# A change to a kernel

A Trainium2 kernel in raw Bass. Each change is traced through the code before it is run; then its result is given, and at the end why.

## The inputs

From the reference program:

~~~python
D_MODEL = 1024
BATCH = 1
SEQ = 256
DEPTH = 2
HEAD_DIM = 64
N_MIX_HEADS = D_MODEL // HEAD_DIM
A_Q_HEADS = N_MIX_HEADS // 2
A_KV_HEADS = 2
B_Q_HEADS = N_MIX_HEADS - A_Q_HEADS
B_KV_HEADS = 2
MIX_WIDTH = (A_Q_HEADS + B_Q_HEADS) * HEAD_DIM
QA_W = A_Q_HEADS * HEAD_DIM
KVA_W = A_KV_HEADS * HEAD_DIM
QB_W = B_Q_HEADS * HEAD_DIM
KVB_W = B_KV_HEADS * HEAD_DIM
IN_WIDTH = QA_W + 2 * KVA_W + QB_W + 2 * KVB_W
SPLITS = [QA_W, QA_W + KVA_W, QA_W + 2 * KVA_W, QA_W + 2 * KVA_W + QB_W,
          QA_W + 2 * KVA_W + QB_W + KVB_W]
BLOCK = 128
WINDOW = 128
GRID_W = 64
ROPE_THETA = 10000.0
ROPE_FREQS = HEAD_DIM // 4
PEER_HEADS = 8
PEER_NKEYS = 128
PEER_EXPERTS = PEER_NKEYS * PEER_NKEYS
PEER_DKEY = 256
PEER_TOPK = 16
PEER_CHUNK = 128
DEEPNORM_ALPHA = (2.0 * DEPTH) ** 0.25
DEEPNORM_BETA = (8.0 * DEPTH) ** -0.25
LN_EPS = 1e-5
RMS_EPS = 1e-6
NEG_INF = -1e30
DEPTH_2 = 1
CTX_LEN = 256
H_RET = 4
RET_DK = 128
RET_DV = 128
RET_W = H_RET * RET_DV
H_GDN = 4
def setup_inputs(seed=0):
    out = dict(first_inputs(seed))
    for name, value in second_inputs(seed + 1).items():
        if name != "x":
            out[name + "_2"] = value
    return out
def setup_inputs(seed=0):
    import zlib
    import numpy as np
    out = dict(_drawn_inputs(seed))
    spreads = {}
    factors = {'qn_g': 5.567,
     'kn_g': 4.302,
     'sink': 8.0,
     'gn_a_g': 3.649,
     'gn_b_g': 3.804,
     'norm_mix_post_2': 4.389,
     'norm_ffn_post_2': 6.248,
     'ret_gn_w_2': 5.081,
     'gdn_norm_w_2': 3.755}
    for name, (base, spread) in spreads.items():
        noise = np.random.default_rng([zlib.crc32(name.encode()), seed]).standard_normal(out[name].shape)
        drawn = base * np.exp(spread * noise) if base else spread * noise
        out[name] = jnp.asarray(drawn.astype(out[name].dtype))
    for name, factor in factors.items():
        out[name] = (out[name] * factor).astype(out[name].dtype)
    return out
~~~

## The kernel

This version passes the check below. Parts that the changes do not touch are left out, as marked.

~~~python
import concourse.bass as bass
from concourse import mybir
from contextlib import ExitStack
from itertools import chain
P = 128
ALU = mybir.AluOpType
ACT = mybir.ActivationFunctionType
F32 = mybir.dt.float32
U32 = mybir.dt.uint32
AX = mybir.AxisListType.X
T, D, NC_ = 256, 1024, 2
LAYERS = 2
# ... lines 13 to 32 left out
class Engine:
    def __init__(self, e, sem, at):
        self.e, self.sem, self.at, self.n, self.seen = e, sem, at, 0, {}
    def wait_ge(self, sem, value):
        if value and self.seen.get(sem.num, 0) < value:
            self.seen[sem.num] = value
            self.e.wait_ge(sem, value)
    def done(self, ins, *names):
        ins.then_inc(self.sem, 1)
        self.n += 1
        self.tell(*names)
    def tell(self, *names):
        for name in names:
            self.at.put(name, self.sem, self.n)
class Vector(Engine):
    def tt(self, o, a, b, op, *names, chain=True):
        if chain:
            self.wait_ge(self.sem, self.n)
        self.done(self.e.tensor_tensor(o, a, b, op), *names)
    def ts(self, o, a, s1, s2, op0, op1, *names, chain=True):
        if chain:
# ... lines 54 to 58 left out
    def stt(self, o, a, s, b, op0, op1, *names, chain=True):
        if chain:
# ... lines 61 to 80 left out
    def replace8(self, o, m, a, x, *names, chain=True):
        if chain:
            self.wait_ge(self.sem, self.n)
        self.done(self.e.match_replace(out=o, in_to_replace=m, in_values=a, imm_value=x), *names)
class Scalar(Engine):
    def act(self, o, a, f, *names, chain=True, **k):
        if chain:
# ... lines 88 to 118 left out
def together(*gens):
    gens = list(gens)
    while gens:
        for g in list(gens):
            if next(g, together) is together:
                gens.remove(g)
        if gens:
            yield
def run(*gens):
    for _ in together(*gens):
        pass
# ... lines 130 to 136 stand in the diff
ROUTE_PIECES, EXP_AT, WEIGHTS_AT = 24, 50, 54
# ... lines 138 to 145 stand in the diff
class Side:
    def __init__(self, x, ar, o, t, rows, convs, convs2=()):
        def v(name, n, form, **k):
            return ar(o[name], 1024 * n).rearrange(form, **k)
        self.x, self.tag, self.ar, self.t = x, "x" if x else "ctx", ar, t
        self.row_blocks, self.conv_blocks, self.conv_blocks2 = rows, convs, convs2
        self.Rk, self.Rv = (v(n, 1, "p (c n) -> p c n", c=2) for n in ("Rk", "Rv"))
# ... lines 153 to 197 left out
def build(nc, d, out):
    import numpy as np
    ctx = ExitStack()
    with ctx:
        def sb(name, n, dt=F32):
            return ctx.enter_context(nc.sbuf_tensor(name, [P, n], dt))
        def sem(name):
            return ctx.enter_context(nc.semaphore(name))
# ... lines 206 to 209 left out
        gath_sems = [sem(f"gather{i}_landed") for i in range(GATHERS)]
# ... lines 211 to 217 left out
        flag = ctx.enter_context(nc.sbuf_tensor("flag", [P, 1], U32))
        h_sb = sb("h", 2048)
        hT_sb = sb("hT", 2048)
        ring = sb("ring", RING * 1024)
# ... lines 222 to 227 left out
        banks = [ctx.enter_context(nc.psum_tensor(f"ps{i}", [P, 512], F32)) for i in range(8)]
# ... lines 229 to 243 left out
        def ar(o, n):
            assert o + n <= ARENA
            return arena[:, o:o + n]
        def R(i, k):
            return ring[:, i * 1024:(i + k) * 1024]
# ... lines 249 to 255 left out
        gsm = [[sm(4) for _ in range(3)] for _ in range(2)]
# ... lines 257 to 263 left out
        nm = smalls["norm_cols"]
        rd = smalls["ret_decay"]
        at = Counts()
        S4 = ar(20480, 2048).rearrange("p (s n) -> p s n", s=4)
        ctx_side = Side(False, ar, {"Rk": 9600, "Rv": 10624, "GG": 11648, "GkT": 13696}, 16768,
# ... lines 269 to 284 stand in the diff
                      [(1, "Gv", 8, 8)])
        moe_side = MoeSide(ar, modT, iu)
        def piece(wave, *which):
# ... lines 288 to 294 stand in the diff
                if old:
                    pe.wait_ge(*at("out", *old))
# ... lines 297 to 312 left out
            def rows_mm(tag, xT, w, n, *ready, nk=8, woff=0, wstride=512, grain=8, among=range(8)):
# ... lines 314 to 326 left out
                pe.tell(("used", *tag))
# ... lines 328 to 334 left out
            def attention(l):
# ... lines 336 to 344 left out
                for i in range(3):
                    pe.wait_ge(*at("loaded", "w_in", l, i))
                    for c in range(2):
# ... lines 348 to 350 left out
                        for k in range(8):
                            t = pe.mm(b[:, :], hT[:, k, c * P:(c + 1) * P], R(4 * i, 4)[:, k * 512:(k + 1) * 512],
                                      k == 0, k == 7)
                        pe.done(t, ("ps", "proj", l, i, c))
                    pe.tell(("used", "w_in", l, i))
# ... lines 356 to 407 left out
                for c in range(2):
# ... lines 409 to 414 left out
                    for i in range(2):
                        pe.wait_ge(*at("loaded", "w_o", l, i))
                        b = fresh("wo", l, c, i)
                        for k in range(8):
                            t = pe.mm(b[:, :], hT[:, k, c * P:(c + 1) * P], R(12 + 4 * i, 4)[:, k * 512:(k + 1) * 512],
                                      k == 0, k == 7)
                        pe.done(t, ("ps", "wo", l, c, i))
                        if c == 1:
                            pe.tell(("used", "w_o", l, i))
            def peer(l, background):
                qT = ar(14720, 4096).rearrange("p (m t) -> p m t", m=16)
                keys = R(12, 2)
# ... lines 427 to 432 left out
                def queries(i, c):
                    b = fresh("q", l, i, c)
                    pe.wait_ge(*at("loaded", "wq", l, i))
                    for k0 in (0, 4):
                        pe.wait_ge(*at("out", "hT", s, c, k0))
                    for m in range(4):
                        for k in range(8):
                            t = pe.mm(b[:, m * P:(m + 1) * P], R(WQ_AT[i], 4)[:, k * 512 + m * P:k * 512 + (m + 1) * P],
                                      hT[:, k, c * P:(c + 1) * P], k == 0, k == 7)
                    pe.done(t, ("ps", "q", l, i, c))
                    if c == 1:
                        pe.tell(("used", "wq", l, i))
                def scores(c, hf):
                    for j in (2 * hf, 2 * hf + 1):
                        b = fresh("s", l, c, j)
                        pe.wait_ge(*at("loaded", "keys", l))
                        pe.wait_ge(*at("out", "q", l, j, c))
                        for m in range(4):
                            hp = 4 * j + m
                            t = pe.mm(b[:, m * P:(m + 1) * P], qT[:, hp, c * P:(c + 1) * P], keys[:, hp * P:(hp + 1) * P])
                        pe.done(t, ("ps", "s", l, c, j))
                    pe.tell(("used", "keys", l))
                def weighted_sum(n, two):
# ... lines 456 to 460 left out
                    pe.done(t, ("used", "gather", l, n))
                    if k == 127:
                        pe.tell(("ps", "acc", l, c, 0), ("ps", "acc", l, c, 1))
# ... lines 464 to 472 left out
                for n in range(256):
                    if n % 128 == 0:
                        two = [fresh("acc", l, n // 128, x, among=SUMS[n // 128]) for x in range(2)]
# ... lines 476 to 479 left out
            def modulation(i0, i1):
                def columns(i):
                    b = fresh("mod columns", i, among=OTHERS)
# ... lines 483 to 486 left out
                for i in range(i0, i1):
                    if i > i0:
                        columns(i - 1)
                    b = fresh("mod", i, among=OTHERS)
                    pe.wait_ge(*at("loaded", "w_mod", i))
                    pe.wait_ge(*at("silu"))
                    for k in range(8):
# ... lines 494 to 499 stand in the diff
            def row_features(s, xT, among, *ready):
                for name, i, area in s.row_blocks:
                    yield from rows_mm((s.tag, name), xT, R(area, 4), 512, ("loaded", s.tag, name), *ready,
# ... lines 503 to 505 left out
                for name, X in (("Rk", s.Rk), ("Rq", s.Rq)):
# ... lines 507 to 514 left out
            def conv_features(s, xT, kinds, at_, among, *ready):
                cvv = s.T(at_ + 2, 2).rearrange("p (m t) -> p m t", m=4)
                for a, name, area, f0 in kinds:
                    w = R(area, 4)
                    yield
                    for m0 in (0, 2):
                        b = fresh(s.tag, name, m0, among=among)
                        pe.wait_ge(*at("loaded", s.tag, name))
                        for r in ready:
                            pe.wait_ge(*at(*r))
                        for m in (m0, m0 + 1):
                            for k in range(8):
                                t = pe.mm(b[:, (m - m0) * 256:(m - m0) * 256 + 256],
                                          w[:, k * 512 + m * P:k * 512 + (m + 1) * P], xT[:, k, :], k == 0, k == 7)
                        pe.done(t, ("ps", s.tag, name, m0))
                        yield
                    pe.tell(("used", s.tag, name))
                    for _ in range(3):
                        yield
                    for c in range(2):
                        b = fresh(s.tag, name, "t", c, among=among)
                        pe.wait_ge(*at("silu", s.tag, name))
                        turn4(b, lambda m: cvv[:, m, c * P:(c + 1) * P], 0, s.tag, name, "t", c)
                        yield
                    if a != 1:
                        yield from turn_pairs((s.tag, name, "T"), lambda c, k, a=a: s.GG[:, a, c, k * P:(k + 1) * P], 4,
                                              ("unit", s.tag, name, 0), ("unit", s.tag, name, 1), among=among)
            def gdn_chunk(s, dr, c, TT, among):
                tri = C("triF") if dr == 0 else C("triB")
                GR, Dm, DT, Am, AT, Xm, XT, Pm, U, WT, kk, vn, qe = TT
# ... lines 545 to 553 left out
                for cc in range(2):
                    pe.wait_ge(*at("out", s.tag, "Gk", "T", cc, 0))
# ... lines 556 to 601 left out
            def ret_chunk(s, dr, c, kd, qe, among):
                S = S4[:, dr, :]
                ck = slice(c * P, (c + 1) * P)
                g = (s.tag, "ret", dr, c)
                if s.x:
                    b = fresh(*g, "O", among=among)
                    pe.wait_ge(*at(*g, "qe"))
                    heads_mm(b, lambda sl, hd: [(qe[:, sl], S[:, sl])], ("ps", *g, "O"))
                    yield
                    if dr == 0:
                        b = fresh(*g, "kq", among=among)
                        for cc in range(2):
                            pe.wait_ge(*at("out", s.tag, "RkT", cc, 0))
                            pe.wait_ge(*at("out", s.tag, "RqT", cc, 0))
                        heads_mm(b, lambda sl, hd: [(s.RkT[:, hd, ck], s.RqT[:, hd, ck])], ("ps", *g, "kq"))
                        yield
                        b = fresh(*g, "o", among=among)
                        pe.wait_ge(*at("out", *g, "kq"))
                        heads_mm(b, lambda sl, hd: [(kd[:, sl], s.Rv[:, c, sl])], ("ps", *g, "o"))
                        yield
                b = fresh(*g, "S", among=among)
                pe.wait_ge(*at(*g, "kd"))
                pe.wait_ge(*at("out", s.tag, "Rv", c))
                heads_mm(b, lambda sl, hd: [(kd[:, sl], s.Rv[:, c, sl])], ("ps", *g, "S"))
                yield
            def context_rows():
                s = ctx_side
                xn = s.T(0, 4).rearrange("p (c n) -> p c n", c=2)
                for _ in range(3):
                    yield
                yield from turn_pairs(("hcT",), lambda c, k: xn[:, c, k * P:(k + 1) * P], 8, ("hc", 0), ("hc", 1),
                                      among=OTHERS)
                ready = [("out", "hcT", c, k0) for c in range(2) for k0 in (0, 4)]
                yield from row_features(s, hcT, OTHERS, *ready)
                yield from gate_columns(s, hcT, OTHERS)
# ... lines 637 to 647 stand in the diff
                run(turn_pairs(("hxT",), lambda c, k: xn[:, c, k * P:(k + 1) * P], 8, ("hx", 0), ("hx", 1)))
                ready = [("out", "hxT", c, k0) for c in range(2) for k0 in (0, 4)]
                run(row_features(s, hT, (0, 1), *ready), conv_features(s, hT, s.conv_blocks, 0, (2, 3), *ready),
                    conv_features(s, hT, s.conv_blocks2, 8, (4, 5), *ready), gate_columns(s, hT, (6, 7), *ready), idle(4))
                lane_b = R(0, 7)
                def gdn_lane(dr, TT, among):
                    for c in ((0, 1) if dr == 0 else (1, 0)):
                        yield from gdn_chunk(s, dr, c, TT, among)
                def ret_lane():
                    for dr, cs_ in ((0, (0, 1)), (1, (1, 0))):
                        for c in cs_:
                            yield from ret_chunk(s, dr, c, s.T(13), s.T(14), (6,))
                def gates():
                    for i in range(6):
                        for c in range(2):
# ... lines 663 to 665 left out
                            for k in range(8):
                                t = pe.mm(b[:, :], hT[:, k, c * P:(c + 1) * P], R(13, 4)[:, k * 512:(k + 1) * 512],
# ... lines 668 to 671 left out
                        pe.tell(("used", "gate", i))
# ... lines 673 to 679 left out
                for r, area in ((0, 0), (1, 13)):
                    for i in range(2):
                        run(rows_mm(("merge", r, i), yT[:, r * 4:r * 4 + 4, :], R(area, 4), 512, ("loaded", "merge", r),
# ... lines 683 to 685 left out
                for i, area in ((0, 7), (1, 0)):
                    run(rows_mm(("mo", i), hT, R(area, 4), 512, ("loaded", "w_o2", i), *ready))
# ... lines 688 to 698 left out
            def moe():
                m = moe_side
                ready = [("out", "h2T", c, k0) for c in range(2) for k0 in (0, 4)]
                run(rows_mm(("router",), hT, R(19, 1), 64, ("loaded", "router"), *ready, wstride=64))
                for f in range(4):
# ... lines 704 to 706 left out
                    for k in range(8):
                        t = pe.mm(b[:, (f % 2) * 256:(f % 2 + 1) * 256], R(12, 4)[:, k * 512 + f * P:k * 512 + (f + 1) * P],
# ... lines 709 to 728 left out
                for c in range(2):
                    for n in range(2):
                        b = fresh("ysh", c, n)
                        for f in range(2):
                            t = pe.mm(b[:, :], hv[:, f, c * P:(c + 1) * P],
                                      R(16, 2)[:, f * 1024 + n * 512:f * 1024 + n * 512 + 512], f == 0, f == 1)
# ... lines 735 to 846 left out
        def vector_program(v):
# ... lines 848 to 899 left out
            def attention(l):
# ... lines 901 to 945 left out
                def lane(br, c):
                    n = 2 * c + 1 - br
                    return ar(8192 + 2048 * n, 2048), *(ar(19712 + 24 * n + 8 * i, 8) for i in range(3))
# ... lines 949 to 1023 left out
            def peer(l, background):
# ... lines 1025 to 1076 left out
                def finish(c):
# ... lines 1078 to 1081 left out
                    yield from layer_norm_parts(2 * l + 2, (c,), R(14, 1), R(15, 1), (("ln2", l, 0), ("ln2", l, 1)))
# ... lines 1083 to 1104 left out
                    pass
                v.tell(("used", "ln2", l))
            def modulation(i0, i1):
# ... lines 1108 to 1113 stand in the diff
                    v.tt(modT[:, part], pv[:, :, 0], smalls["b_mod"][:, part], ALU.add, ("out", "mod columns", i))
                    if i < 4:
                        v.tt(cmT[:, part], pv[:, :, 1], smalls["b_mod"][:, part], ALU.add, ("out", "mod columns", i))
# ... lines 1117 to 1138 left out
            def row_features(s):
# ... lines 1140 to 1147 left out
                for name, X, XT in (("Rk", s.Rk, s.RkT), ("Rq", s.Rq, s.RqT)):
# ... lines 1149 to 1170 left out
            def conv_features(s, kinds, at_, lane):
                cw = smalls["conv"].rearrange("p (j f) -> p j f", j=3)
                raw, cv, scr2 = s.T(at_, 2), s.T(at_ + 2, 2), s.T(at_ + 4, 1)
                ss, rs = sc8["css" + lane][:, 0:4], sc8["crs" + lane][:, 0:4]
                rw = raw.rearrange("p (m t) -> p m t", m=4)
                cvv = cv.rearrange("p (m t) -> p m t", m=4)
                for a, name, area, f0 in kinds:
                    for _ in range(3):
                        yield
                    for m in range(4):
# ... lines 1181 to 1186 left out
                        if m == 3:
                            v.tell(("conv", s.tag, name))
# ... lines 1189 to 1217 left out
            def gdn_chunk(s, dr, c, TT, smalls3):
# ... lines 1219 to 1239 left out
                last = heads(GR, 4)[:, :, end:end + 1].rearrange("p h x -> p (h x)")
# ... lines 1241 to 1265 left out
                Gk, Gv = s.GG[:, 0, c, :], s.GG[:, 1, c, :]
                rv, rk, kt = Dm, Am, Xm
                v.tt(heads(rv, 4), heads(Gv, 4), bc(bec, 2, P), ALU.mult)
                v.tt(heads(rk, 4), heads(Gk, 4), bc(bec, 2, P), ALU.mult)
                v.tt(heads(rk, 4), heads(rk, 4), bc(gc, 2, P), ALU.mult, (*g, "rk"))
                v.tt(heads(kt, 4), heads(Gk, 4), bc(ekt, 2, P), ALU.mult)
# ... lines 1272 to 1284 left out
                if s.x:
                    O = s.Ogdn[:, c, :]
# ... lines 1287 to 1290 left out
                v.tt(S, S, tile_of(*g, "S")[:, :], ALU.add, ("out", *g, "S"))
            def ret_chunk(s, dr, c, kd, qe, Dret):
                S = S4[:, dr, :]
                ck = slice(c * P, (c + 1) * P)
                g = (s.tag, "ret", dr, c)
                if s.x:
                    v.wait_ge(*at(*g, "exp"))
                    v.tt(heads(qe, 4), heads(qe, 4), s.RqT[:, :, ck], ALU.mult, (*g, "qe"))
                    yield
                    O = s.Oret[:, c, :]
                    v.wait_ge(*at("ps", *g, "O"))
                    v.tt(O, O, tile_of(*g, "O")[:, :], ALU.add, ("out", *g, "O"))
                    if dr == 0:
                        yield
                        v.wait_ge(*at("ps", *g, "kq"))
                        v.tt(kd, Dret, tile_of(*g, "kq")[:, :], ALU.mult, ("out", *g, "kq"))
                        yield
                        v.wait_ge(*at("ps", *g, "o"))
                        v.tt(O, O, tile_of(*g, "o")[:, :], ALU.add, ("out", *g, "o"))
                v.wait_ge(*at("decays"))
                v.wait_ge(*at("out", s.tag, "Rk", c))
                v.tt(heads(kd, 4), heads(s.Rk[:, c, :], 4), bc(dec[:, 4 * dr:4 * dr + 4], 2, P), ALU.mult, (*g, "kd"))
                yield
                v.wait_ge(*at("ps", *g, "S"))
                v.tt(heads(S, 4), heads(S, 4), bc(cd[:, 4 * dr:4 * dr + 4], 2, P), ALU.mult)
                v.tt(S, S, tile_of(*g, "S")[:, :], ALU.add, ("out", *g, "S"))
            def context_rows():
                s = ctx_side
                v.fill(ar(20480, 2048), 0.0)
                xn = s.T(0, 4).rearrange("p (c n) -> p c n", c=2)
                yield
                yield
                rms("hc", xn, ctx_rows, sc8["css"], sc8["crs"])
                yield
                yield from turned_affine(hcT, ("hcT",), gsc, cmT)
                yield from row_features(s)
                yield from gate_columns(s)
# ... lines 1328 to 1339 stand in the diff
                xn = s.T(0, 4).rearrange("p (c n) -> p c n", c=2)
                rms("hx", xn, h, st["ss"], st["rs"])
                run(turned_affine(hT, ("hxT",), gsx, modT))
                run(row_features(s), conv_features(s, s.conv_blocks, 0, ""), conv_features(s, s.conv_blocks2, 8, "2"),
                    gate_columns(s), ret_matrix(s.T(15), s.T(14)[:, 0:P], s.T(14)[:, P:2 * P]))
                lane_b = R(0, 7)
                gt = R(7, 4).rearrange("p (c n) -> p c n", c=2)
                rg = R(11, 1).rearrange("p (c n) -> p c n", c=2)
                gz = R(12, 1).rearrange("p (c n) -> p c n", c=2)
                for name in ("Rk", "Rv", "Rq", "Gk", "Gv", "Gq"):
                    v.wait_ge(*at("used", s.tag, name))
                def gdn_lane(dr, TT):
                    for c in ((0, 1) if dr == 0 else (1, 0)):
                        yield from gdn_chunk(s, dr, c, TT, gsm[dr])
                def ret_lane():
                    for dr, cs_ in ((0, (0, 1)), (1, (1, 0))):
                        for c in cs_:
                            yield from ret_chunk(s, dr, c, s.T(13), s.T(14), s.T(15))
# ... lines 1358 to 1368 left out
                v.tell(("used", "lane_b"))
# ... lines 1370 to 1372 left out
                nw = R(17, 1)
                def out_norm(kind, c, y, g, o, mean, n):
# ... lines 1375 to 1380 left out
                    v.tell(("y in", kind, c))
# ... lines 1382 to 1411 left out
                add_gated("mix", mo, modT[:, 16:24], ar(7168, 1024), ar(8192, 2048).rearrange("p (c n) -> p c n", c=2),
                          R(18, 1))
# ... lines 1414 to 1629 left out
        def scalar_program(a):
# ... lines 1631 to 1657 left out
            def squares(s, c, scratch):
                a.wait_ge(*at("cent", s, c))
                a.act(scratch, h[:, c, :], ACT.Square, ("sq", s, c), accum_out=st["ss"][:, c:c + 1])
# ... lines 1661 to 1665 left out
            def attention(l):
# ... lines 1667 to 1692 left out
                for c in range(2):
                    squares(2 * l + 1, c, ar(8192 + 1024 * c, 1024))
            def peer(l, background):
# ... lines 1696 to 1711 left out
                def weigh(n):
# ... lines 1713 to 1717 left out
                    if n > 1:
                        a.wait_ge(*at("used", "gather", l, n - 2))
# ... lines 1720 to 1728 left out
                        scores(c, hf)
                exp_of(0)
# ... lines 1731 to 1743 stand in the diff
                    a.wait_ge(*at("ps", "mod", i))
# ... lines 1745 to 1750 stand in the diff
                a.wait_ge(*at("inputs"))
                a.act(t16, smalls["cvec"], ACT.Sigmoid, ("sigmoid c",))
# ... lines 1753 to 1756 left out
            def row_features(s):
                for name, _, _ in s.row_blocks:
                    for _ in range(3):
                        yield
                    X = s.Rk if name == "Rk" else s.Rv if name == "Rv" else s.Rq
                    for c in range(2):
                        a.wait_ge(*at("ps", s.tag, name, c))
                        a.act(X[:, c, :], tile_of(s.tag, name, c)[:, :], ACT.Copy, ("out", s.tag, name, c),
                              scale=P ** -0.5 if name == "Rk" else 1.0)
                if not s.x:
                    return
                for name, XT in (("Rk", s.RkT), ("Rq", s.RqT)):
# ... lines 1769 to 1781 left out
            def conv_features(s, kinds, at_):
                raw, cv = s.T(at_, 2), s.T(at_ + 2, 2)
                rw = raw.rearrange("p (m t) -> p m t", m=4)
                last = None
                for kind, name, area, f0 in kinds:
                    for _ in range(3):
                        yield
                    for m0 in (0, 2):
                        if last:
                            a.wait_ge(*at("silu", s.tag, last))
                        a.wait_ge(*at("ps", s.tag, name, m0))
                        a.cp(rw[:, m0:m0 + 2, :], tile_of(s.tag, name, m0)[:, :].rearrange("p (m t) -> p m t", m=2),
                             ("out", s.tag, name, m0))
                    for _ in range(2):
                        yield
                    a.wait_ge(*at("conv", s.tag, name))
                    a.act(raw, cv, ACT.Sigmoid, ("conv sigmoid", s.tag, name))
                    yield
                    for c in range(2):
                        yield
                    if kind != 1:
                        yield from turned(s.GkT if kind == 0 else s.GqT, (s.tag, name, "T"), 4)
                    last = name
# ... lines 1805 to 1810 left out
            def gdn_chunk(s, dr, c, TT, smalls3):
                end = P - 1 if dr == 0 else 0
                GR, Dm, DT, Am, AT, Xm, XT, Pm, U, WT, kk, vn, qe = TT
# ... lines 1814 to 1819 left out
                last = heads(GR, 4)[:, :, end:end + 1].rearrange("p h x -> p (h x)")
# ... lines 1821 to 1823 left out
                a.act(eg, last, ACT.Exp)
# ... lines 1825 to 1837 left out
            def ret_chunk(s, dr, c, qe, *before):
                g = (s.tag, "ret", dr, c)
                if s.x:
                    for name in before:
                        a.wait_ge(*at(*name))
                    for hd in range(4):
                        a.act(qe[:, hd * P:(hd + 1) * P], C("up1") if dr == 0 else C("down"), ACT.Exp, (*g, "exp"),
                              scale=rd[:, 4 * dr + hd:4 * dr + hd + 1])
                    for _ in range(3 if dr == 0 else 1):
                        yield
                yield
            def context_rows():
                s = ctx_side
                xn = s.T(0, 4).rearrange("p (c n) -> p c n", c=2)
                yield
                yield
                a.wait_ge(*at("loaded", "ctx"))
                rms("hc", xn, ctx_rows, sc8["css"])
                yield
                yield from turned_affine(hcT, ("hcT",), gsc, cmT)
                yield from row_features(s)
                yield from gate_columns(s)
# ... lines 1860 to 1870 stand in the diff
                rms("hx", xn, h, st["ss"], ("h", 4))
                run(turned_affine(hT, ("hxT",), gsx, modT))
                run(row_features(s), conv_features(s, s.conv_blocks, 0), conv_features(s, s.conv_blocks2, 8),
                    gate_columns(s), ret_matrix(s.T(14)[:, 0:P], s.T(14)[:, P:2 * P]))
                lane_b = R(0, 7)
                gt = R(7, 4).rearrange("p (c n) -> p c n", c=2)
                rg = R(11, 1).rearrange("p (c n) -> p c n", c=2)
                gz = R(12, 1).rearrange("p (c n) -> p c n", c=2)
                for name in ("Rk", "Rv", "Rq", "Gk", "Gv", "Gq"):
                    a.wait_ge(*at("used", s.tag, name))
                def gdn_lane(dr, TT):
                    for c in ((0, 1) if dr == 0 else (1, 0)):
                        yield from gdn_chunk(s, dr, c, TT, gsm[dr])
                def ret_lane():
                    a.wait_ge(*at("decay matrix used"))
                    before = []
                    for dr, cs_ in ((0, (0, 1)), (1, (1, 0))):
                        for c in cs_:
                            yield from ret_chunk(s, dr, c, s.T(14), *before)
                            before = [("ps", s.tag, "ret", dr, c, "O")]
# ... lines 1891 to 1920 left out
            def moe():
# ... lines 1922 to 1935 left out
                def experts(wave):
                    steps = WAVES[wave]
                    def turn(s):
# ... lines 1939 to 1941 left out
                        for j in range(4):
                            k = 4 + j
                            a.act(m.XT[s % 2][:, k * P:(k + 1) * P], tile_of("xT", wave, s, 4)[:, j * P:(j + 1) * P],
                                  ACT.Identity, ("out", "xT", wave, s, 4), chain=False,
# ... lines 1946 to 1981 left out
            for c in range(2):
                squares(0, c, ar(0, 1024))
            decays()
            for l in range(LAYERS):
                attention(l)
                if l == 0:
                    peer(l, chain(modulation(0, 4), context_rows(),
                                  conv_features(ctx_side, ctx_side.conv_blocks, 0), idle(5), context_states()))
                else:
                    peer(l, modulation(4, 12))
            second()
        def gpsimd_program(g):
            mhalf = C("mhalf")
            def rsqrt(x, after, *name):
                g.wait_ge(*at(*after))
# ... lines 1997 to 2018 left out
            def peer(l, background):
                def gather(n):
                    i = n % GATHERS
                    g.wait_ge(*at("idx", l, n // 64))
# ... lines 2023 to 2029 stand in the diff
                    counts[i] += 16
                    at.put(("landed", l, n), gath_sems[i], counts[i])
                for n in range(256 + 5):
                    if n < 256:
                        gather(n)
                    if n == NORM_AT[2] + 5:
                        rsqrt(st["rs"][:, 0:1], ("var", 2 * l + 2, 0), "rstd", 2 * l + 2, 0)
                    if n >= 5:
                        advance(background, beside(l, n - 5))
                for _ in background:
                    pass
                rsqrt(st["rs"][:, 1:2], ("var", 2 * l + 2, 1), "rstd", 2 * l + 2, 1)
            counts = [0] * GATHERS
            def row_features(s):
# ... lines 2044 to 2049 left out
                for name, X in (("Rk", s.Rk), ("Rq", s.Rq)):
# ... lines 2051 to 2060 left out
            def conv_features(s, kinds, lane):
                for a, name, area, f0 in kinds:
                    for _ in range(6):
                        yield
                    for c in range(2):
                        yield
                        if a != 1:
                            rsqrt(sc8["crs" + lane][:, 0:4], (s.tag, name, "var", c), s.tag, name, "rstd", c)
                    if a != 1:
                        yield
            def gdn_chunk(s, dr, c, TT):
                GR, Dm, DT, Am, AT, Xm, XT, Pm, U, WT, kk, vn, qe = TT
                tag = (s.tag, dr, c)
                Bs = (Dm, U)
                def level(lv):
                    if lv > 2:
                        g.wait_ge(*at("ps", *tag, "P", lv - 2))
                    g.tt(heads(Bs[lv % 2], 4), heads(AT, 4), bc(C(f"lvl{lv}"), 1, 4), ALU.mult, (*tag, "B", lv))
                for _ in range(3):
                    yield
                g.wait_ge(*at(*tag, "X", 1))
                level(1)
                for lv in range(1, 7):
                    if lv < 6:
                        level(lv + 1)
                    yield
                    yield
                for _ in range(3):
                    yield
            def context_rows():
                s = ctx_side
                yield
                yield
                rsqrt(sc8["crs"][:, 0:2], ("hc", "var"), "hc", "rstd")
                for _ in range(3):
                    yield
                yield from row_features(s)
                for _ in range(3):
                    yield
            def context_states():
# ... lines 2101 to 2109 stand in the diff
                run(row_features(s), conv_features(s, s.conv_blocks, ""), conv_features(s, s.conv_blocks2, "2"))
                lane_b = R(0, 7)
                def gdn_lane(dr, TT):
                    for c in ((0, 1) if dr == 0 else (1, 0)):
                        yield from gdn_chunk(s, dr, c, TT)
# ... lines 2115 to 2170 left out
                rsqrt(st["rs"][:, 0:2], ("ffn", "var"), "ffn", "rstd")
            rsqrt(st["rs"][:, 0:2], ("var", 0, 0), "rstd", 0, 0)
# ... lines 2173 to 2182 stand in the diff
                for name in after:
                    sp.wait_ge(*at(*name))
# ... lines 2185 to 2188 left out
            def block(i, k, src, *names, after=(), sems=ring_sems):
                load(R(i, k)[:, 0:src.shape[-1]], src, sems[i], *names, after=after)
            def row(i, r, *names, after=()):
                block(i, 1, d["rows"][r:r + 1, :].to_broadcast([P, D]), *names, after=after)
            def rows_of(x):
# ... lines 2194 to 2203 stand in the diff
            for name in ("qn_g", "kn_g", "sink", "a_log", "dt_bias", "ret_decay"):
                load(smalls[name], d[name].to_broadcast([P, d[name].shape[1]]), s_in)
            for name in ("b_mod", "cvec", "conv", "norm_cols"):
                load(smalls[name], d[name], s_in, ("inputs",))
            row(16, 0, ("loaded", "ln0", 0))
# ... lines 2209 to 2221 stand in the diff
                row(1, 3 + 5 * l, ("loaded", "ln1", l, 0))
                row(2, 4 + 5 * l, ("loaded", "ln1", l, 1))
                block(4, 4, d["peer_wq"][l, 0], ("loaded", "wq", l, 0), after=[("used", "w_in", l, 1)])
                block(8, 4, d["peer_wq"][l, 1], ("loaded", "wq", l, 1), after=[("used", "w_in", l, 2)])
                block(12, 2, d["peer_keys"][l], ("loaded", "keys", l), after=[("used", "w_o", l, 0)])
                row(14, 5 + 5 * l, ("loaded", "ln2", l, 0))
# ... lines 2228 to 2246 stand in the diff
            row(18, 13, ("loaded", "mix", "post"), after=[("used", "x", "Rq")])
            row(17, 12, ("loaded", "nw"))
            for i, b in enumerate((5, 7, 8, 9, 10, 11)):
                block(13, 4, d["w_in2"][b], ("loaded", "gate", i),
                      after=[("used", "gate", i - 1)] if i else [("used", "x", "Rv"), ("used", "x", "Rq")])
            block(13, 4, d["w_gdn_out"], ("loaded", "merge", 1), after=[("used", "gate", 5)])
            block(0, 4, d["w_ret_out"], ("loaded", "merge", 0), after=[("used", "lane_b")])
            block(19, 1, d["w_router"], ("loaded", "router"))
            block(0, 4, d["w_o2"][1], ("loaded", "w_o2", 1), after=[("used", "merge", 0, 1)])
            block(7, 4, d["w_o2"][0], ("loaded", "w_o2", 0), after=[("mg",)])
            block(12, 4, d["w_gu_sh"], ("loaded", "w_sh gate"), after=[("used", "merge", 1, 1)])
            block(16, 2, d["w_down_sh"], ("loaded", "w_sh"))
            block(18, 1, d["router_bias"].to_broadcast([P, 64]), ("loaded", "router bias"), after=[("mix", "gated")])
# ... lines 2260 to 2263 left out
            load(rows_of(y_tab), ar(6400, 4096).rearrange("p (c n) -> p c n", c=4), s_tab, ("tables",),
                 after=[("rows zero",)])
            load(hT_sb[:, 0:D], d["rows"][14:15, :].to_broadcast([P, D]), s_post, ("loaded", "ffn", "post"),
                 after=[("used", "w_sh")])
            def weights(wave, before):
                sp.wait_ge(*at("order"))
                e = {}
                for n, (s, part, i) in enumerate(PIECES[wave]):
# ... lines 2272 to 2276 left out
                    old = [("used", "piece", wave, *PIECES[wave][n - PLACES][0:2])] if n >= PLACES else before(n)
                    load(piece(wave, s, part, i), src.rearrange("a p n -> (a p) n"), piece_sems[wave][n % PLACES],
                         ("loaded", "piece", wave, s, part, i), after=old)
# ... lines 2280 to 2289 left out
            for x in range(2):
                load(m.sums[x], rows_of(y_tab[x * T:(x + 1) * T, :]), s_yin, ("loaded", "sums"), after=[("second wave",)])
# ... lines 2292 to 2301 left out
        at.known = True
        block = ctx.enter_context(nc.Block())
        @block.sync
        def _(e):
            sync_program(Engine(e, s_sp, at))
        @block.gpsimd
        def _(e):
            gpsimd_program(Gpsimd(e, s_pool, at))
        @block.scalar
        def _(e):
            scalar_program(Scalar(e, s_act, at))
        @block.vector
        def _(e):
            vector_program(Vector(e, s_dve, at))
        @block.tensor
# ... lines 2317 to 2359 left out
    at, o = {}, 0
    for k, v in t.items():
        at[k] = (o, v.shape[1])
        o += v.shape[1]
    return at, o, np.ascontiguousarray(np.concatenate([v.astype(f) for v in t.values()], 1))
# ... lines 2365 to 2396 left out
    r["w_in"] = tiles(a["w_in"])
# ... lines 2398 to 2402 left out
    r["w_mod"] = tiles(a["w_mod_2"][0])
    w = a["w_in_2"][0]
    r["w_in2"] = tiles(np.concatenate([w[:, 0:2048], w[:, 2064:]], 1))
# ... lines 2406 to 2431 left out
~~~

## The check

Each version is built for the chip and then run in the instruction-level simulator with its race detector on. The run must end, and the outputs must be finite and agree with the reference within bounds. A version can fail by a data race, a semaphore race, a deadlock, NaN or inf, wrong values, a read of memory that it has not written, or a refusal by the build. The simulator fills memory that was never written with NaN and refuses most reads of bytes that still belong to an earlier tile.

## Change 1, to the kernel above

~~~diff
--- before.py
+++ after.py
@@ -130,7 +130,7 @@
 def advance(phases, n):
     for _ in range(n):
         next(phases)
-GATHERS = 6
+GATHERS = 8
 SUMS, OTHERS, LATE = ((0, 1), (2, 3)), (4, 5, 6, 7), (4, 5, 6, 7, 0, 1)
 WQ_AT = (4, 8, 16, 0)
 UNITS = [(0, 0), (0, 1), (1, 0), (1, 1)]
@@ -138,8 +138,8 @@
 NORM_AT = (130, 131, 133, 137, 138)
 def beside(l, n):
     if l:
-        return 1 if n in range(4, 104, 10) else 0
-    return 1 if n in range(4, 130, 3) or n in range(138, 252, 3) else 0
+        return 1 if n in range(4, 94, 5) else 0
+    return 1 if n in range(4, 130, 2) or n in range(138, 252, 2) else 0
 def idle(n):
     for _ in range(n):
         yield
@@ -269,16 +269,16 @@
                         [("Rk", 0, 0), ("Rv", 1, 16)], [(0, "Gk", 0, 4), (1, "Gv", 16, 8)])
         ctx_rows = ar(11648, 2048).rearrange("p (c n) -> p c n", c=2)
         hcT = ar(14720, 2048).rearrange("p (k t) -> p k t", k=8)
-        ctx_tiles = [R(i, 1)[:, 512 * j:512 * j + 512] for i in (0, 1, 2, 3, 16, 17, 18, 19) for j in range(2)]
-        ctx_tiles += [ar(14720 + 512 * i, 512) for i in range(9)] + [ar(19328, 512), ar(19840, 512), ar(0, 512)]
-        ctx_lanes = [(ctx_tiles[0:13], ctx_tiles[26]), (ctx_tiles[13:26], ctx_tiles[27])]
+        ctx_tiles = [ar(14720 + 512 * i, 512) for i in range(11)] + [ar(512 * i, 512) for i in (1, 2)]
+        ctx_kd = ar(1536, 512)
+        norm_scratch = ar(2048, 1024)
         SC = ar(0, 4096)
         gs, aa = ar(9056, 256), ar(9312, 256)
         diagonals = [ar(8800, 128), ar(8928, 128)]
         mod_rows = ar(18816, 512)
         def landing(n):
             i = n % GATHERS
-            return R(4 + 2 * i, 2) if i < 5 else ar(6144, 2048)
+            return R(4 + 2 * i, 2) if i < 5 else ar(6144, 2048) if i == 5 else R(2 * i - 12, 2)
         x_side = Side(True, ar, {"Rk": 0, "Rv": 1024, "Rq": 2048, "RkT": 3072, "RqT": 4096, "GG": 5120, "GkT": 8192,
                                  "GqT": 9216, "Oret": 10240, "Ogdn": 11264}, 12288,
                       [("Rk", 0, 0), ("Rv", 1, 12), ("Rq", 4, 16)], [(0, "Gk", 4, 4), (2, "Gq", 0, 0)],
@@ -288,7 +288,7 @@
             i = PIECE_OF[wave][which] % PLACES
             return R(2 * i, 2) if i < 10 else ar(16384 + 2048 * (i - 10), 2048)
         def BG(i):
-            return R(0 if i % 2 == 0 else 16, 4)
+            return R(16, 4)
         def tensor_program(pe):
             def fresh(*name, among=range(8)):
                 b, old = pe.bank(*name, among=among)
@@ -494,6 +494,7 @@
                         t = pe.mm(b[0:2, :], csv[:, k, :], BG(i)[:, k * 512:(k + 1) * 512], k == 0, k == 7)
                     pe.done(t, ("ps", "mod", i), ("used", "w_mod", i))
                     yield
+                    yield
                 columns(i1 - 1)
                 yield
                 yield
@@ -637,11 +638,10 @@
             def context_states():
                 s = ctx_side
                 def lane(dr):
-                    TT, kd = ctx_lanes[dr]
                     for c in ((0, 1) if dr == 0 else (1, 0)):
-                        yield from gdn_chunk(s, dr, c, TT, LATE)
-                        yield from ret_chunk(s, dr, c, kd, None, LATE)
-                return together(lane(0), lane(1))
+                        yield from gdn_chunk(s, dr, c, ctx_tiles, LATE)
+                        yield from ret_chunk(s, dr, c, ctx_kd, None, LATE)
+                return chain(lane(0), lane(1))
             def second():
                 s = x_side
                 xn = s.T(0, 4).rearrange("p (c n) -> p c n", c=2)
@@ -1108,6 +1108,7 @@
                 yield
                 yield
                 for i in range(i0, i1):
+                    yield
                     v.wait_ge(*at("ps", "mod columns", i))
                     pv = tile_of("mod columns", i)[:, 0:8].rearrange("p (j s) -> p j s", s=2)
                     part = slice(4 * i, 4 * i + 4)
@@ -1328,12 +1329,10 @@
             def context_states():
                 s = ctx_side
                 def lane(dr):
-                    TT, kd = ctx_lanes[dr]
                     for c in ((0, 1) if dr == 0 else (1, 0)):
-                        yield from gdn_chunk(s, dr, c, TT, gsm[dr])
-                        yield from ret_chunk(s, dr, c, kd, None, None)
-                yield from together(lane(0), lane(1))
-                v.tell(("used", "ctx lanes"))
+                        yield from gdn_chunk(s, dr, c, ctx_tiles, gsm[dr])
+                        yield from ret_chunk(s, dr, c, ctx_kd, None, None)
+                return chain(lane(0), lane(1))
             def second():
                 s = x_side
                 v.fill(ar(10240, 2048), 0.0)
@@ -1731,13 +1730,13 @@
                 for n in range(256):
                     weigh(n)
                     if n == NORM_AT[1]:
-                        squares(2 * l + 2, 0, ar(0, 1024))
+                        squares(2 * l + 2, 0, norm_scratch)
                     if n % 64 == EXP_AT and n < 192:
                         exp_of(n // 64 + 1)
                     advance(background, beside(l, n))
                 for _ in background:
                     pass
-                squares(2 * l + 2, 1, ar(0, 1024))
+                squares(2 * l + 2, 1, norm_scratch)
             def modulation(i0, i1):
                 yield
                 for i in range(i0, i1):
@@ -1745,6 +1744,7 @@
                     if i > i0:
                         a.wait_ge(*at("ps", "mod columns", i - 1))
                     a.cp(mod_rows[0:2, :], tile_of("mod", i)[0:2, :], ("out", "mod", i))
+                    yield
                     yield
                 yield
             def decays():
@@ -1860,11 +1860,10 @@
             def context_states():
                 s = ctx_side
                 def lane(dr):
-                    TT, kd = ctx_lanes[dr]
                     for c in ((0, 1) if dr == 0 else (1, 0)):
-                        yield from gdn_chunk(s, dr, c, TT, gsm[dr])
+                        yield from gdn_chunk(s, dr, c, ctx_tiles, gsm[dr])
                         yield from ret_chunk(s, dr, c, None)
-                return together(lane(0), lane(1))
+                return chain(lane(0), lane(1))
             def second():
                 s = x_side
                 xn = s.T(0, 4).rearrange("p (c n) -> p c n", c=2)
@@ -2023,7 +2022,8 @@
                     if n >= GATHERS:
                         g.wait_ge(*at("used", "gather", l, n - GATHERS))
                     else:
-                        g.wait_ge(*at("used", "wq", l, i // 2) if i < 4 else at("used", "keys", l))
+                        g.wait_ge(*at("used", "wq", l, i // 2) if i < 4 else at("used", "keys", l) if i < 6 else
+                                  at("used", "wq", l, 3))
                     g.e.indirect_dma_start(
                         out=landing(n), out_offset=None, in_=d["peer_uv"],
                         in_offset=bass.IndirectOffsetOnAxis(ap=idx_u[:, n:n + 1], axis=0)).then_inc(gath_sems[i], 16)
@@ -2101,9 +2101,9 @@
                 s = ctx_side
                 def lane(dr):
                     for c in ((0, 1) if dr == 0 else (1, 0)):
-                        yield from gdn_chunk(s, dr, c, ctx_lanes[dr][0])
-                        yield
-                return together(lane(0), lane(1))
+                        yield from gdn_chunk(s, dr, c, ctx_tiles)
+                        yield
+                return chain(lane(0), lane(1))
             def second():
                 s = x_side
                 rsqrt(st["rs"][:, 0:2], ("hx", "var"), "hx", "rstd")
@@ -2173,10 +2173,10 @@
             for l in range(LAYERS):
                 attention(l)
                 if l == 0:
-                    peer(l, chain(idle(6), context_rows(), conv_features(ctx_side, ctx_side.conv_blocks, ""), idle(5),
+                    peer(l, chain(idle(10), context_rows(), conv_features(ctx_side, ctx_side.conv_blocks, ""), idle(5),
                                   context_states()))
                 else:
-                    peer(l, idle(10))
+                    peer(l, idle(18))
             second()
         def sync_program(sp):
             def load(o, src, sem, *names, after=()):
@@ -2194,10 +2194,10 @@
                 return x.rearrange("(c p) n -> p c n", p=P)
             def modulate(blocks, before):
                 for i in blocks:
-                    block(0 if i % 2 == 0 else 16, 4, d["w_mod"][i], ("loaded", "w_mod", i),
-                          after=[("used", "w_mod", i - 2) if i - blocks[0] > 1 else before[i % 2]])
+                    block(16, 4, d["w_mod"][i], ("loaded", "w_mod", i),
+                          after=[("used", "w_mod", i - 1) if i > blocks[0] else before])
             def ctx_block(i, name, before):
-                block(0 if i % 2 == 0 else 16, 4, d["w_in2"][i], ("loaded", "ctx", name), after=[before])
+                block(16, 4, d["w_in2"][i], ("loaded", "ctx", name), after=[before])
             counts = {}
             load(cst[:, :], d["consts"], s_in)
             load(h, rows_of(d["x"]), s_in)
@@ -2209,13 +2209,13 @@
             row(17, 1, ("loaded", "ln0", 1))
             for l in range(LAYERS):
                 last = [("used", "gather", 0, 255)] if l else []
-                block(0, 4, d["w_in"][l, 0], ("loaded", "w_in", l, 0), after=[("used", "ctx lanes")] if l else ())
+                block(0, 4, d["w_in"][l, 0], ("loaded", "w_in", l, 0), after=last)
                 block(4, 4, d["w_in"][l, 1], ("loaded", "w_in", l, 1), after=last)
                 block(8, 4, d["w_in"][l, 2], ("loaded", "w_in", l, 2), after=last)
                 block(12, 4, d["w_o"][l, 0], ("loaded", "w_o", l, 0),
                       after=[*last, ("used", "ln2", 0)] if l else ())
                 block(16, 4, d["w_o"][l, 1], ("loaded", "w_o", l, 1),
-                      after=[("used", "ctx lanes")] if l else [("used", "ln0")])
+                      after=[("used", "ctx", "Gv")] if l else [("used", "ln0")])
                 if l == 0:
                     load(gab_sb[:, :], d["w_gab"], s_gab, ("loaded", "ctx", "gab"), ("loaded", "x", "gab"))
                 row(0, 2 + 5 * l, ("loaded", "gn", l), after=[("used", "w_in", l, 0)])
@@ -2228,19 +2228,19 @@
                 row(15, 6 + 5 * l, ("loaded", "ln2", l, 1))
                 block(16, 4, d["peer_wq"][l, 2], ("loaded", "wq", l, 2), after=[("used", "w_o", l, 1)])
                 block(0, 4, d["peer_wq"][l, 3], ("loaded", "wq", l, 3), after=[("used", "gn", l), ("used", "ln1", l)])
-                before = [("used", "wq", l, 3), ("used", "wq", l, 2)]
+                before = ("used", "wq", l, 2)
                 if l == 0:
                     load(ctx_rows, rows_of(d["ctx"]), s_ctx, ("loaded", "ctx"), after=[("out", "s", 0, 1, 3)])
                     modulate(range(0, 4), before)
-                    ctx_block(0, "Rk", ("used", "w_mod", 2))
-                    ctx_block(1, "Rv", ("used", "w_mod", 3))
-                    ctx_block(2, "Gk", ("used", "ctx", "Rk"))
-                    ctx_block(3, "Gv", ("used", "ctx", "Rv"))
+                    ctx_block(0, "Rk", ("used", "w_mod", 3))
+                    ctx_block(1, "Rv", ("used", "ctx", "Rk"))
+                    ctx_block(2, "Gk", ("used", "ctx", "Rv"))
+                    ctx_block(3, "Gv", ("used", "ctx", "Gk"))
                 else:
                     modulate(range(4, 12), before)
-            block(0, 4, d["w_in2"][0], ("loaded", "x", "Rk"), after=[("used", "w_mod", 10)])
             block(16, 4, d["w_in2"][4], ("loaded", "x", "Rq"), after=[("used", "w_mod", 11)])
-            block(4, 4, d["w_in2"][2], ("loaded", "x", "Gk"), after=[("used", "gather", 1, 255)])
+            block(0, 4, d["w_in2"][0], ("loaded", "x", "Rk"), after=[("used", "gather", 1, 255)])
+            block(4, 4, d["w_in2"][2], ("loaded", "x", "Gk"), after=[])
             block(8, 4, d["w_in2"][3], ("loaded", "x", "Gv"), after=[])
             block(12, 4, d["w_in2"][1], ("loaded", "x", "Rv"), after=[("used", "ln2", 1)])
             block(0, 4, d["w_in2"][6], ("loaded", "x", "Gq"), after=[("used", "x", "Rk")])
~~~

### Trace

**1. Hunks, in diff order.**
- `GATHERS` 6 → 8: two more `gath_sems` and landing slots.
- `beside`: new background advance points.
- `ctx_tiles`: one set of 13 arena tiles, plus `ctx_kd` = `ar(1536,512)` and `norm_scratch` = `ar(2048,1024)`.
- `landing`: slots 6 and 7 added.
- `BG`: always `R(16,4)`.
- PE, vector and scalar `modulation`: one more `yield` per block.
- `context_states` on four engines: `together` → `chain` with shared tiles. The tell `("used","ctx lanes")` goes.
- Scalar `squares` scratch: `ar(0,1024)` → `norm_scratch`.
- GpSimd first-gather waits, and `idle(10)`, `idle(18)`.
- Sync: `modulate` and `ctx_block` all go to ring 16, with new `after` names. The x loads `Rq`, `Rk`, `Gk` are reordered.

**2. Landing slots.** i=6 gives `R(0,2)` and i=7 gives `R(2,2)`. Ring 0–3 last held `wq` 3 (`WQ_AT[3]` = 0). The first gathers there wait on `at("used","wq",l,3)`, told at `c == 1` of `queries`. Later trips wait on `("used","gather",l,n-8)`. Gather 255 lands in slot 7. The `w_in` l=1 load into ring 0 and the `x Rk` load both wait on `("used","gather",l,255)`. `x Gk` into ring 4 has `after=[]`, but the sequencer issues it after that wait has passed. The vector's reads of the landing slots are left out.

**3. Ring 16.** The chain is wq 2 → w_mod 0..3 → Rk → Rv → Gk → Gv → `w_o` l=1 block 1. Each load waits on the "used" name of its predecessor. The Side areas `("Rk", 0, 0)` and `(0, "Gk", 0, 4)` are not changed. The third field of `row_blocks` is the area: `for name, i, area in s.row_blocks`, read as `R(area, 4)`. So ctx `Rk` has area 0, and `Rv` has area 16. In `conv_blocks` the fields are `a, name, area, f0`, so `Gk` has area 0 and `Gv` has area 16.

**4. Does PE read the ctx weights where sync puts them?** The new `ctx_block` is `block(16, 4, d["w_in2"][i], ("loaded","ctx",name), ...)` for every i. PE `row_features` calls `rows_mm((s.tag,name), xT, R(area,4), ...)`, which is `R(0,4)` for Rk. PE `conv_features` has `w = R(area, 4)`, which is `R(0,4)` for Gk. The diff prints the line `[("Rk", 0, 0), ("Rv", 1, 16)], [(0, "Gk", 0, 4), (1, "Gv", 16, 8)])` as unchanged context. The weights therefore land in ring 16–19 and PE reads ring 0–3. This does not close.

**5. What ring 0–3 holds then.** It is now landing slots 6 and 7, written by indirect DMA at n = 6, 7, 14, 15 and so on. The background at l=0 is modulation(0,4), then `context_rows`. On GpSimd the modulation stands as `idle(10)`. Advances fall on n = 4, 6, 8, …, so 10 advances end at n=22. PE `context_rows` then has 3 yields plus those of `turn_pairs`, so the Rk matmuls are emitted from about n = 28 onward. The yield counts of `turn_pairs` and `rows_mm` are left out.

**6. Are those reads ordered against the gathers?** The Rk matmuls wait on `("loaded","ctx","Rk")` and `("out","hcT",…)`. Take them as emitted after `weighted_sum(n)` with n even, near 34.
- Gather m waits on `("used","gather",l,m-8)`, so gathers up to n+8 may be issued once PE finishes n. Among the eight gathers n+1..n+8, one goes to slot 6 and one to slot 7.
- For n=34: gather 38 waits on used 30 and gather 39 on used 31. Both are PE counts reached before the Rk matmuls. PE has waited for neither landing by then, since it meets 38 only at `weighted_sum(38)`.
- For n=38: slot 7 (gather 39) is unconsumed, and gather 46 waits only on used 38.
- GpSimd interleaves `advance(background, beside(l, n-5))` after `gather(n)`. Its background waits could order gathers beyond n+5 behind PE, but not those up to n+5. For n=32 that range is 33..37, which misses slots 6 and 7. Gather 38 then follows GpSimd's background step for n=32. The printed part of that step shows no wait on `("used","ctx","Rk")`, and lines 2044–2049 are left out.
- Gk repeats the pattern. It reads `R(0,4)` in two steps, m0 = 0 and 2, at n and n+2. GpSimd's `conv_features` yields six times with no wait before its first `rsqrt`.

No semaphore joins the gather DMA writing `R(0,2)`/`R(2,2)` with these PE reads in either direction. The Trainium skill, "DMA: Bandwidth & Descriptors", states that only the full completion count shows a DMA has landed. These are an unordered DMA write and a PE read of the same SBUF bytes. The bytes are written and finite, so NaN is not expected. The values would also be wrong, because expert rows take the place of weights.

**7. Can the run reach that point?** The change needs enough advances and no `StopIteration` from `next(phases)`.
- l=1: `range(4,94,5)` has 18 entries, matching `idle(18)`. PE gives 2·8+2 = 18. Scalar gives 1+16+1 = 18. Vector gives 2+16 = 18 if its left-out loop tail holds one yield, which the earlier total of 10 implies.
- l=0: 63 + 57 = 120 advances, against 42 + 38 = 80 before. Modulation adds 4 phases and the serial lanes double. From GpSimd, `gdn_chunk` has 3+12+3 = 18 yields plus 1, so a lane has 38 and two have 76. Before that come 10, the context rows (8 plus row features), conv 9+8 = 17, and idle 5. The sum is 116 plus the row-feature yields, 3 per block by the scalar code, so 6, giving 122. That is at least 120, and the rest drains in `for _ in background`.

Phase alignment in modulation: PE runs mod i at phase 2i+1 and columns(i) at 2i+3. Scalar copies at 2i+2. Vector's wait comes after 3+2i yields, at phase 2i+4. Each consumer trails its producer. The load of w_mod i waits on used w_mod i−1, which PE reaches two phases earlier, so no cycle forms.

**8. Shared ctx tiles.**
- The tiles cover 14720–20352 and 512–1536, with `ctx_kd` at 1536–2048. `S4` starts at 20480, so there is no overlap.
- `norm_scratch` covers 2048–3072, clear of the tiles. It lies inside `SC`, as the earlier scratch did, and the release of `SC` is in left-out lines.
- Consecutive chunks in one lane already reused a tile set. The order between lane 0 c=1 and lane 1 c=1 rests on waits in lines that are left out.
- The removed tell `("used","ctx lanes")` had two waiters, and both were rewritten.

**9. LATE banks.** Banks 0 and 1 are free only after the c=0 sums finish. States start after 10+14+17+5 = 46 advances, near n=96, earlier than before. `fresh` waits on `("out", *old)` if it takes an acc bank. That could stall or corrupt the sum. The bank chooser is left out. This point comes later than step 6 in any case.

**10. Weighing.** The mismatch of step 4 is certain on every schedule. Its first visible form is the unordered read of `R(0,4)` against the gathers into slots 6 and 7, near n≈30 of layer 0. The race detector should stop there, before wrong values reach the comparison and before the bank question of step 9 arises. The forecast is a data race.

Verdict before the run: it fails with a data race (chance of passing: 3 in 100).

### Result

The version failed with a data race.

~~~text
RaceCondition: Single-core race (core 0)
READ(ring) without proper synchronization with prior op WRITE(ring) that updates gather6_landed to 80, but this READ only waited on gather6_landed >= 64. The prior op is SDMA packets on SWDGE queue 0 (qPoolDynamic) engines 0,1,2,3,4,5,6,7,8,9,10,11,12,13,14,15 (#38 on engine 0).
Prior Instruction I-3732 :  PL DMACopy out=[dt.float32@ring_set:[[20480, 128], [1, 2048]]] in=[dt.float32@in_peer_uv_set:[[2048, 32768], [1, 2048]], dt.uint32@idx_u_set+38:[[256, 128], [1, 1]], R[Pool_last_index_3730]] queue=qPoolDynamic mode=Copy oob_is_err=True cce_op=AluOpType.bypass single_packet=False ant_dge_precooked=False  update:S[gather6_landed]+=16
Current Instruction I-20614 :  PE Matmult wait:S[dve_done]>=355 out=[dt.float32@ps6_set:[[512, 128], [1, 512]]] in=[dt.float32@ring_set:[[20480, 128], [1, 512]], dt.float32@arena_set+14720:[[22528, 128], [1, 128]]] start_tensor_calc=True stop_tensor_calc=False tile_size=(128, 128) tile_position=(0, 0) 
~~~

## Trying a fix

Step 4 found it. I-20614 reads ring column 0 against hcT at arena 14720, while I-3732 (gather 38, slot 6) writes there: 80 updated, 64 awaited. Rk and Gk need area 16. Separately, step 9's early start likely lets LATE pick unfinished sum banks; OTHERS avoids them.

~~~diff
--- before.py
+++ after.py
@@ -267,5 +267,5 @@
         S4 = ar(20480, 2048).rearrange("p (s n) -> p s n", s=4)
         ctx_side = Side(False, ar, {"Rk": 9600, "Rv": 10624, "GG": 11648, "GkT": 13696}, 16768,
-                        [("Rk", 0, 0), ("Rv", 1, 16)], [(0, "Gk", 0, 4), (1, "Gv", 16, 8)])
+                        [("Rk", 0, 16), ("Rv", 1, 16)], [(0, "Gk", 16, 4), (1, "Gv", 16, 8)])
         ctx_rows = ar(11648, 2048).rearrange("p (c n) -> p c n", c=2)
         hcT = ar(14720, 2048).rearrange("p (k t) -> p k t", k=8)
@@ -640,6 +640,6 @@
                 def lane(dr):
                     for c in ((0, 1) if dr == 0 else (1, 0)):
-                        yield from gdn_chunk(s, dr, c, ctx_tiles, LATE)
-                        yield from ret_chunk(s, dr, c, ctx_kd, None, LATE)
+                        yield from gdn_chunk(s, dr, c, ctx_tiles, OTHERS)
+                        yield from ret_chunk(s, dr, c, ctx_kd, None, OTHERS)
                 return chain(lane(0), lane(1))
             def second():
~~~

All four context weight blocks are now read from ring 16, where they land, and each load waits for the block before it. Banks 4 to 7 keep the states off banks 0 and 1, whose sum is still open near n=96. Four banks for one chunk at a time should suffice, against six shared by two lanes before. Remaining risks are the shared tiles between chained lanes, their overlap with hcT, and arena columns 512 to 3072 inside SC, all partly ordered by left-out lines. Chance of passing: 62 in 100.

The patched version passed the check.

The run confirms that areas 16 for `Rk` and `Gk` cure the race; the patched version was not run on a chip. The change's eight landing slots, early start and chained lanes stay. The switch from `LATE` to `OTHERS` was a guess at the left-out bank chooser, and no run tested it alone, so its need is unproven. It gives up banks 0 and 1 for the context states.

## Why change 1 failed

The Trainium skill, "DMA: Bandwidth & Descriptors", states that only a DMA's full increment shows its data landed. Before the change no gather landed in ring 0–3, and `Rk` and `Gk` were loaded there, each read behind its `"loaded"` wait. The code settles that a chip would be harmed: PE would multiply by gathered expert rows in place of `w_in2` (not run).

The trace in hindsight. The cause was found. Step 4 decided it, and step 6 named gather 38 into slot 6, the write that the message reports. Step 6's "gather 46 waits only on used 38" leaves out the printed wait on `at("idx", l, n // 64)`, which does not order a gather against the `Rk` read. Step 6's "No semaphore joins" is too wide: the reported read is ordered behind the gathers into slot 6 up to 30 by PE's own waits, and gather 46 waits on PE's count for gather 38, which comes after that read; gather 38 is the one in slot 6 that is ordered neither way. Its "yields six times" is seven in the printed `conv_features`, six and then one in the loop over `c`, which does not touch the cause. Step 7's 122 rested on "3 per block by the scalar code" for GpSimd's left-out `row_features` lines; the results show only that no version ran out of phases. The `n` near 34 in step 6 was a guess over left-out yield counts; the wait value 64 puts the read after PE is ordered behind gather 30 and before it is ordered behind gather 38. Steps 2, 8 and 9 rested on left-out lines. The patched version passed with the arena layout of step 8 unchanged. Step 9's bank doubt stays open: the failing run did not reach a verdict on it, and the patched version no longer uses `LATE` for PE's context states.

To carry over. When a change moves where a DMA loads a buffer, or hands a ring area to a new writer, check every table that gives the consumer its address, unchanged context lines included. Then confirm that no reader of the moved buffer still points at the reassigned area, and that any other reader of that area is ordered against the new writer.
